# A change to a kernel

A Trainium2 kernel in Tile. Each change is traced through the code before it is run; then its result is given, and at the end why.

## The inputs

From the reference program:

~~~python
D_MODEL = 1024
BATCH = 1
SEQ = 512
DEPTH = 2
GRID_W = 64
CTX_LEN = 256
MIX_WIDTH = D_MODEL
F_GROUPS = 4
F_CH = MIX_WIDTH // 2 // F_GROUPS
F_WIDTH = F_GROUPS * F_CH
H_DIFF = 4
DH = MIX_WIDTH // 2 // H_DIFF // 2
DV = 2 * DH
QK_WIDTH = H_DIFF * 2 * DH
ATT_WIDTH = H_DIFF * DV
F0 = 0
Q0 = F0 + F_WIDTH
K0 = Q0 + QK_WIDTH
V0 = K0 + QK_WIDTH
G0 = V0 + ATT_WIDTH
EVEN_IN = G0 + MIX_WIDTH
CONV_WIDTH = MIX_WIDTH
CONV_K = 3
ODD_IN = 4 * CONV_WIDTH
N_EVEN = (DEPTH + 1) // 2
N_ODD = DEPTH // 2
ROPE_BASE = 10000.0
Q_BLOCK = 128
EPS = 1e-6
ATTN_SCALE = DH ** -0.5
HEAD_DIM = 64
A_HEADS = 8
A_KV = 2
B_HEADS = 8
B_KV = 2
C_HEADS = 16
D_FF = 2816
WINDOW = 128
NA_KH = 8
NA_KW = 16
ROPE_THETA = 10000.0
EVEN_IN_2 = (A_HEADS + 2 * A_KV + B_HEADS + 2 * B_KV) * HEAD_DIM
EVEN_OUT = (A_HEADS + B_HEADS) * HEAD_DIM
ODD_IN_2 = 3 * C_HEADS * HEAD_DIM
ODD_OUT = C_HEADS * HEAD_DIM
NEG_INF = -1e30
_drawn_inputs = setup_inputs
def setup_inputs(seed=0):
    out = dict(first_inputs(seed))
    for name, value in second_inputs(seed + 1).items():
        if name != "x":
            out[name + "_2"] = value
    return out
def setup_inputs(seed=0):
    import zlib
    import numpy as np
    out = dict(_drawn_inputs(seed))
    spreads = {}
    factors = {'even_q_norm': 8.0,
     'even_k_norm': 8.0,
     'even_lambda_q1': 8.0,
     'even_subln': 6.927,
     'mix_norm_2': 2.692,
     'a_q_norm_2': 8.0,
     'a_k_norm_2': 8.0,
     'b_sink_2': 64.0,
     'c_rel_bias_2': 7.107}
    for name, (base, spread) in spreads.items():
        noise = np.random.default_rng([zlib.crc32(name.encode()), seed]).standard_normal(out[name].shape)
        drawn = base * np.exp(spread * noise) if base else spread * noise
        out[name] = __import__('jax').numpy.asarray(drawn.astype(out[name].dtype))
    for name, factor in factors.items():
        out[name] = (out[name] * factor).astype(out[name].dtype)
    return out
~~~

## The kernel

This version passes the check below. Parts that the changes do not touch are left out, as marked.

~~~python
import math
from contextlib import ExitStack
from itertools import chain
import numpy as np
import concourse.bass as bass
import concourse.tile as tile
from concourse import mybir
F32 = mybir.dt.float32
F32R = mybir.dt.float32r
I32 = mybir.dt.int32
AF = mybir.ActivationFunctionType
ALU = mybir.AluOpType
# ... lines 13 to 16 left out
S = 512
SC = 256
GRID_W = 64
def f32(ap):
    return ap.bitcast(F32)
class Kernel:
# ... lines 23 to 28 left out
        self.filler = iter(())
        self.xs = []
    def pool(self, es, name, bufs=1, **k):
        if "space" not in k:
            k["reuse_waits"] = "tile"
        return es.enter_context(self.tc.tile_pool(name=name, bufs=bufs, **k))
    def P2(self, name="p2"):
        return self.pp.tile([128, 1024], F32, tag="p", name=name, bufs=2)
    def PQ(self, name):
        return self.pq.tile([128, 1024], F32, tag="q", name=name, bufs=1)
# ... lines 39 to 49 left out
        return self.pp.tile([128, S], F32, tag="s", name=name, bufs=1)
    def PX(self, name):
        self.turn ^= 1
        return self.pp.tile([128, S], F32, tag="gs"[self.turn], name=name, bufs=1)
    def chunk(self, src, n=1024, eng=None):
        nc = self.nc
        eng = eng or nc.vector
        raw = self.wp.tile([128, 1024], F32, tag="raw", name="raw", bufs=3)
        nc.sync.dma_start(raw[:, :n], src)
        h = self.wp.tile([128, 1024], F32R, tag="wh", name="wh", bufs=3)
        lo = self.wp.tile([128, 1024], F32R, tag="wl", name="wl", bufs=3)
        nc.scalar.copy(h[:, :n], raw[:, :n])
        eng.tensor_tensor(lo[:, :n], raw[:, :n], f32(h[:, :n]), ALU.subtract)
        return h, lo
    def mm3g(self, ps, ah, al, bh, bl, start, stop):
        t = self.nc.tensor
        t.matmul(ps, ah, bh, start=start, stop=False)
        yield
        t.matmul(ps, ah, bl, start=False, stop=False)
        yield
        t.matmul(ps, al, bh, start=False, stop=stop)
        yield
    def mm3(self, *a):
        for _ in self.mm3g(*a):
            pass
    def fill(self, n):
        for _ in range(n):
            next(self.filler, None)
    def drain(self):
        for _ in self.filler:
            pass
    def rsqrt(self, pool, out, v, scale, tag, act=False):
        nc = self.nc
        shape = [int(s) for s in out.shape]
# ... lines 84 to 107 left out
    def setup(self):
        nc, ctx = self.nc, self.ctx
        self.cp = self.pool(ctx, "const")
        self.pp = self.pool(ctx, "psum", bufs=4, space=PSUM)
        self.pq, self.n_pq, self.pq_stack = None, 0, ctx.enter_context(ExitStack())
        self.q_banks()
        self.wp = self.pool(ctx, "weights", bufs=3)
        self.npool = self.pool(ctx, "norm")
        cp = self.cp
        self.cols = cp.tile([128, 161], F32, name="cols")
        nc.sync.dma_start(self.cols, self.d["cols"])
        self.ones = cp.tile([128, 128], F32, name="ones")
# ... lines 120 to 122 left out
        self.ident = self.load_const(cp, "ident", (128, 128))
        self.adc = cp.tile([128, 96], F32, name="adc")
        self.lam = cp.tile([128, 1], F32, name="lam")
    def X(self, m):
        return self.xs[m // 4][:, m % 4]
    def x_half(self, i):
# ... lines 129 to 131 left out
        self.xs.append(t)
    def col(self, i):
        return self.cols[:, i:i + 1]
    def norm_tiles(self):
        xh = self.npool.tile([128, 8, S], F32R, tag="xh", name="xh")
        xl = self.npool.tile([128, 8, S], F32R, tag="xl", name="xl")
        return xh, xl
    def sumsq(self, acc, src, m, eng=None):
        nc = self.nc
        if m == 0:
            nc.scalar.activation(acc, src, AF.Square)
        else:
            sq = self.npool.tile([128, S], F32, tag="sq", name="sq", bufs=2)
            w = int(src.shape[-1])
            nc.scalar.activation(sq[:, :w], src, AF.Square)
            (eng or nc.gpsimd).tensor_tensor(acc, acc, sq[:, :w], ALU.add)
    def norm_in(self, g0):
        nc = self.nc
        xh, xl = self.norm_tiles()
        acc = self.npool.tile([128, S], F32, tag="acc", name="acc")
        def one(m):
            g = self.col(g0 + m)
            x = self.X(m)
            nc.scalar.activation(xh[:, m], x, AF.Identity, scale=g)
# ... lines 156 to 169 stand in the diff
        return r
    def norm_cols(self, pool, acc, n, scale, tag, act=False, ps=None):
        nc = self.nc
        ps = ps or self.P1("ps_c")
# ... lines 174 to 188 stand in the diff
    def norm_R(self, acc, n=S, scale=1.0 / 1024.0, r=None):
        if r is None:
            r = self.norm_cols(self.npool, acc, n, scale, "rn")
        return self.norm_bcast(self.norm_diag(r, n), n)
    def ffn(self, f, xh, xl, acc, nxt, permute=False):
        nc = self.nc
        gu, dn = self.d["ffn_gu"], self.d["ffn_dn"]
        with ExitStack() as es:
            ap = self.pool(es, f"act{f}")
            ah = ap.tile([128, 22, S], F32R, name="ah")
            al = ap.tile([128, 22, S], F32R, name="al")
            for j in range(22):
                ps = self.P3("gu")
                for part in range(2):
                    wh, wl = self.chunk(gu[f, j, part])
                    for k in range(8):
                        s = slice(k * 128, k * 128 + 128)
                        self.mm3(ps[:, part * S:part * S + S], wh[:, s], wl[:, s], xh[:, k], xl[:, k], k == 0, k == 7)
                if j == 0:
                    Rb = self.norm_R(acc)[:, None, :].to_broadcast([128, 2, S])
# ... lines 209 to 212 left out
                nc.scalar.copy(ah[:, j], gs[:, 1])
                nc.vector.tensor_tensor(al[:, j], gs[:, 1], f32(ah[:, j]), ALU.subtract)
            for m in range(8):
                ps = self.PX("dn")
                for c, n in ((0, 8), (8, 8), (16, 6)):
                    wh, wl = self.chunk(dn[f, m][:, c * 128:(c + n) * 128], n * 128)
# ... lines 219 to 221 left out
                if permute:
                    xn = ap.tile([128, 8, 8, 8], F32, tag="perm", name="perm")
# ... lines 224 to 231 left out
    def _layer0(self):
# ... lines 233 to 236 left out
        ch = cc.tile([128, 8, SC], F32R, name="ch")
        cl = cc.tile([128, 8, SC], F32R, name="cl")
        xh, xl = self.norm_tiles()
# ... lines 240 to 249 left out
        with ExitStack() as es:
# ... lines 251 to 256 left out
            def project_u():
                raw = []
# ... lines 259 to 261 left out
            def project_q():
                raw = []
                yield from self.l0_project(2, raw, xh, xl)
                st["q"] = self.l0_evac(re, raw, "qr")
            def project_v():
                raw = []
# ... lines 268 to 279 left out
            self.drain()
            qr = st["q"]
            self.filler = project_v()
            uh, ul = st["u"]
            dh, dl = qs("dh"), qs("dl")
            wh, wl = self.l0_dft_tables(dh, dl)
            for g in range(4):
                self.fill(2)
# ... lines 288 to 290 left out
                self.fill(14)
                self.l0_dft_channels(wh, wl, ab, fo[:, g])
                if g == 0:
                    self.ada_out(0)
                    self.ada_acc(ra, 1)
            q1, q2 = [None, None], [None, None]
            for half in range(2):
                q1[half], q2[half] = qs("q1"), qs("q2")
            for i in range(4):
                hl = self.l0_post(re, qr[:, i], rs[:, i], tabs, i, True)
                if i == 1:
                    self.ada_out(1)
                    self.ada_acc(ra, 2)
                for half in range(2):
                    maps = range(4 * half, 4 * half + 4)
# ... lines 306 to 312 stand in the diff
        with ExitStack() as es:
            rf = self.pool(es, "l0attn")
            yh, yl, head = self.l0_attention(rf, q1, q2, ks, st["v"], xh, xl, fo, qs, gate_w)
        self.x_half(1)
        right_b.close()
        acc = self.l0_out(yh, yl, head)
        right.close()
        return acc
    def l0_start(self, rc, xh, xl, ch, cl, raw):
        nc, d = self.nc, self.d
        sc = self.cp.tile([128, 8, 2], F32, name="silu_c")
        nc.scalar.activation(sc, self.cols[:, 64:80].rearrange("p (k v) -> p k v", v=2), AF.Silu)
# ... lines 325 to 330 left out
        def load(i):
            w = rc.tile([128, 8, S], F32, tag="adw", name="adw", bufs=3)
            for k in range(0, 8, 2):
                nc.sync.dma_start(w[:, k:k + 2], d["ada0"][i, :, k:k + 2])
            ada.append(w)
        def params(i):
            pr = self.pp.tile([128, S], F32, tag="g", name="ada", bufs=1)
            for k in range(8):
                nc.tensor.matmul(pr[0:2], sc[:, k], ada[i][:, k], start=k == 0, stop=k == 7)
                if k == 7:
                    rows = rc.tile([2, S], F32, tag="rows", name="rows", bufs=2)
                    nc.scalar.copy(rows, pr[0:2])
                    ada[i] = rows
                yield
        def columns(i):
            rows = ada[i]
            pt = self.P1("adat")
            for j in range(4):
                nc.tensor.transpose(pt[:, 2 * j:2 * j + 2], rows[:, j * 128:j * 128 + 128], self.ident[0:2, 0:2])
            for m in (2 * i, 2 * i + 1):
                o = m % 2 * 4
                nc.vector.tensor_tensor(mod[:, m], pt[:, o:o + 4].rearrange("p (s v) -> p s v", v=2),
                                        self.cols[:, 16 + m:32 + m:8, None].to_broadcast([128, 2, 2]), ALU.add)
                nc.vector.tensor_scalar(G[:, m], mod[:, m, 1], 1.0, self.col(m), ALU.add, ALU.mult)
        def modulation(i):
# ... lines 356 to 415 stand in the diff
        ps = self.pp.tile([128, S], F32, tag=tag, name="adar", bufs=1)
        for j in range(4):
            nc.tensor.matmul(ps[:, j:j + 1], self.ada_sums[:, j * 128:j * 128 + 128], self.one_col, start=True, stop=True)
        g = slice(group * 4, group * 4 + 4)
        nc.vector.tensor_tensor(self.adc[:, g], ps[:, 0:4], self.cols[:, 32 + group * 4:36 + group * 4], ALU.add)
# ... lines 421 to 436 stand in the diff
                for n, (ah, al, i) in enumerate(toks):
                    t = slice(i * 128, i * 128 + 128)
                    yield from self.mm3g(ps[n // 2][:, (n % 2) * 512:(n % 2) * 512 + 512], ah[:, kk, t], al[:, kk, t],
                                         wh[:, s], wl[:, s], kk == 0, kk == 7)
    def l0_evac(self, pool, raw, name):
        out = pool.tile([128, 2 * len(raw), S], F32, tag="l0raw", name=name)
        for i, ps in enumerate(raw):
            self.evac(out[:, 2 * i:2 * i + 2], ps[:, :].rearrange("p (a c) -> p a c", a=2))
        return out
    def l0_evac_split(self, raw, h, lo):
        nc = self.nc
        for i, ps in enumerate(raw):
            v = ps[:, :].rearrange("p (a c) -> p a c", a=2)
            t = slice(2 * i, 2 * i + 2)
            nc.scalar.copy(h[:, t], v)
            nc.vector.tensor_tensor(lo[:, t], v, f32(h[:, t]), ALU.subtract)
    def rope_tables(self, pool, g0):
# ... lines 454 to 458 left out
        tabs = [self.npool.tile([128, 2, 4, 64], F32, tag="R", name="tabq"),
                self.npool.tile([128, 2, 4, 64], F32, tag="sq", name="tabk", bufs=2)]
# ... lines 461 to 466 left out
    def head_rs(self, pool, raw, nt, nh):
        nc = self.nc
        ss = pool.tile([128, 6, 8], F32, tag="ss", name="ss")
        step = 3 if nt == 6 else 2
        for i in range(0, nt, step):
            sq = pool.tile([128, 1536], F32, tag="hl", name="sqh", bufs=2)
# ... lines 473 to 478 left out
    def rope(self, pool, xs, cos, sin, eng=None):
# ... lines 480 to 483 left out
        for n, (x, c, s) in enumerate(zip(xs, cos, sin)):
            shape = [int(v) for v in x.shape]
# ... lines 486 to 503 left out
    def token_split(self, pool, y, nh, both, bufs=2):
# ... lines 505 to 530 left out
    def l0_dft_tables(self, dh, dl):
        nc, d = self.nc, self.d
        for i in range(2):
            raw = self.wp.tile([128, 1024], F32, tag="raw", name="raw", bufs=3)
# ... lines 535 to 541 left out
        ps = self.PX("dft1")
# ... lines 543 to 546 left out
        A = ps[:, :].rearrange("p (a n) -> p a n", a=2)
# ... lines 548 to 565 left out
    def l0_attention(self, rf, q1, q2, ks, v, xh, xl, fo, qs, gate_w):
        nc, d = self.nc, self.d
        NK = SC + S
        st, head = {}, []
        yh, yl = [None, None], [None, None]
# ... lines 571 to 589 left out
        def combine(u):
# ... lines 591 to 595 left out
            nc.vector.scalar_tensor_tensor(p0, p0, sm[:, 2:3], p1, ALU.mult, ALU.subtract)
        def transposed(u):
            p = st.pop(("p", u, 0))
            if u % 2 == 0:
                st["a", u // 2] = rf.tile([128, 6, 256], F32, tag="at", name="at", bufs=2)
            at = st["a", u // 2]
            pt = self.PQ("at")
            for kt in range(6):
                nc.tensor.transpose(pt[:, kt * 128:kt * 128 + 128], p[:, kt * 128:kt * 128 + 128], self.ident)
            nc.scalar.copy(at[:, :, u % 2 * 128:u % 2 * 128 + 128], pt[:, 0:NK].rearrange("p (k q) -> p k q", k=6))
        def values(pair):
            h, qp = divmod(pair, 2)
            at = st.pop(("a", pair))
            po = self.P1("av")
            for kt in range(6):
                nc.tensor.matmul(po[:, 0:256], v[:, kt, h * 128:h * 128 + 128], at[:, kt], start=kt == 0, stop=kt == 5)
                if kt % 2:
                    yield
            o = rf.tile([128, 256], F32, tag="o", name="o", bufs=2)
            nc.scalar.copy(o, po[:, 0:256])
            sq = rf.tile([128, 256], F32, tag="osq", name="osq")
            nc.scalar.activation(sq, po[:, 0:256], AF.Square)
# ... lines 618 to 624 stand in the diff
            R = self.norm_bcast(st.pop(("dg", pair)), 256)
            yy = y[:, h, qp * 256:qp * 256 + 256]
            nc.vector.scalar_tensor_tensor(o, o, self.sub4, R[:, :256], ALU.mult, ALU.mult)
            nc.vector.tensor_tensor(yy, yy, o, ALU.mult)
        def split(half, m, src):
# ... lines 630 to 636 stand in the diff
                ps = self.pp.tile([128, S], F32, tag="g", name="gate", bufs=1)
                wh, wl = w
                if n < 7:
                    w = self.chunk(d["w_g0"][order[n + 1]], eng=nc.gpsimd)
                for k in range(8):
                    s = slice(k * 128, k * 128 + 128)
                    yield from self.mm3g(ps, wh[:, s], wl[:, s], xh[:, k], xl[:, k], k == 0, k == 7)
                sg = self.npool.tile([128, S], F32, tag="sq", name="sg", bufs=2) if m < 4 else y[:, m - 4]
                with self.tc.high_priority():
                    nc.scalar.activation(sg, ps, AF.Tanh, scale=0.5)
                    nc.vector.scalar_tensor_tensor(sg, sg, 1.0, ps, ALU.add, ALU.mult)
                if m < 4:
# ... lines 649 to 668 stand in the diff
                for m in range(2):
                    split(1, m, y[:, m])
                self.filler = out()
                self.fill(9)
            if s < 16 and not even and 0 <= pair - 1:
                subln(pair - 1)
            if s >= 16 and even:
                subln(pair - 1)
            if s == 16:
                split(1, 2, y[:, 2])
            if s in (1, 6, 11):
                self.ada_out(2 + s // 5)
            if s in (2, 7, 12):
                self.ada_acc(rf, 3 + s // 5)
            if s == 17:
                self.ada_out(5)
            av = values(pair) if even and 0 <= pair < 8 else iter(())
# ... lines 686 to 689 left out
            self.fill(fills[0])
            next(av, None)
            if not even and 0 <= pair < 8:
                subln_rows(pair)
            if 0 <= s - 2 < 16:
                transposed(s - 2)
            self.fill(fills[1])
            next(av, None)
            if s < 16:
                scores(s, 1)
            next(av, None)
            self.fill(fills[2])
            next(av, None)
        self.drain()
        split(1, 3, y[:, 3])
        return yh, yl, head
# ... lines 706 to 749 stand in the diff
                    for part in range(2):
                        wh, wl = self.chunk(d["w_in1"][j, 2 * pair + part])
                        for k in range(8):
                            s = slice(k * 128, k * 128 + 128)
                            self.mm3(p[:, part * S:part * S + S], wh[:, s], wl[:, s], xh[:, k], xl[:, k], k == 0, k == 7)
                    ps.append(p)
                u = us[j % 2]
                cg = lp.tile([128, S], F32, tag="cg", name="cg", bufs=2)
                nc.scalar.copy(cg, ps[0][:, 0:S])
                nc.vector.tensor_tensor(u[:, 1:S + 1], cg, ps[0][:, S:2 * S], ALU.mult)
                w = [self.col(81 + 3 * j + t) for t in range(3)]
                cv = lp.tile([128, S], F32, tag="cvs", name="cvs", bufs=2)
                nc.vector.tensor_scalar(cv, u[:, 0:S], w[0], None, ALU.mult)
                nc.vector.scalar_tensor_tensor(cv, u[:, 1:S + 1], w[1], cv, ALU.mult, ALU.add)
                nc.vector.scalar_tensor_tensor(cv, u[:, 2:S + 2], w[2], cv, ALU.mult, ALU.add)
                sg = lp.tile([128, S], F32, tag="sgc", name="sgc", bufs=2)
# ... lines 766 to 768 left out
                nc.scalar.copy(yh[:, j], cv)
                nc.vector.tensor_tensor(yl[:, j], cv, f32(yh[:, j]), ALU.subtract)
            nxt = self.norm_in(105)
            self.w_out(d["w_out1"], lambda k: (yh[:, k], yl[:, k]), lambda m: self.adc[:, 24 + m:25 + m], nxt[3])
        return nxt
    def w_out(self, w, y, gate, one):
        nc = self.nc
        for m in range(8):
            ps = self.P3("wo")
            wh, wl = self.chunk(w[m])
# ... lines 779 to 784 left out
    def even(self, xh, xl, acc):
        with self.tc.manual_schedule(engines={mybir.EngineType.PE}):
            return self._even(xh, xl, acc)
    def _even(self, xh, xl, acc):
        nc, d = self.nc, self.d
        es = ExitStack()
# ... lines 791 to 793 left out
        rb = self.npool.tile([128, 2, 4, 64], F32, tag="sq", name="rope1", bufs=2)
# ... lines 795 to 810 left out
            out = ep.tile([128, S], F32, tag="raw", name="rawh", bufs=2)
# ... lines 812 to 815 left out
        def head_norm(v, nh):
            sq = ep.tile([128, 2, 4, 64], F32, tag="t1", name="sqh", bufs=2)
# ... lines 818 to 823 left out
        def post(kind, hf, tp, ps):
            tt = slice(2 * tp, 2 * tp + 2)
            cols = slice(tp * 256, tp * 256 + 256)
# ... lines 827 to 834 left out
            raw = scaled(ps, r[1] if kind == "qb" else r[0], tp)
# ... lines 836 to 881 left out
        for n in range(10):
# ... lines 883 to 886 left out
            self.drain()
        mask = self.npool.tile([128, S], F32, tag="acc", name="mask")
        nc.sync.dma_start(mask[:, 0:384], d["win_mask"])
        self.filler = chain(*(unit(n, *units[n]) for n in (10, 11)))
        qq = [qs[i] for i in (("qa", 0), ("qa", 1), ("qb", 0), ("qb", 1))]
        nxt = self.even_attention(ep, qq, kk, vv, mask, sink, turns[8:10], slot)
# ... lines 893 to 895 left out
    def even_attention(self, ep, qs, kk, vv, mask, sink, turns, slot):
        nc, d = self.nc, self.d
        st = {}
# ... lines 899 to 907 left out
        def scores(u):
# ... lines 909 to 912 left out
            for i in range(2):
                n = 2 * qp + i
                lo, hi = span(u, i)
# ... lines 916 to 920 left out
            with self.tc.high_priority():
                if u < 16:
                    nc.vector.tensor_reduce(sm[:, 0:2], ps[:, :].rearrange("p (a k) -> p a k", a=2), AX.X, ALU.max, negate=True)
                    src = [ps[:, 0:S], ps[:, S:2 * S]]
                else:
                    for i in range(2):
                        n = 2 * qp + i
                        lo, hi = span(u, i)
# ... lines 929 to 934 left out
                    src = [p[:, 0, 0:(span(u, 0)[1] - span(u, 0)[0]) * 128], p[:, 1, 0:(span(u, 1)[1] - span(u, 1)[0]) * 128]]
# ... lines 936 to 948 left out
        def turn(u):
# ... lines 950 to 952 left out
            todo = [(i, (kb - span(u, i)[0]) * 128) for kb, qq in blocks(u) for i in qq]
            for n in range(0, len(todo), 4):
# ... lines 955 to 958 left out
                src, dst = slice(0, len(part) * 128), slice(n * 128, (n + len(part)) * 128)
# ... lines 960 to 962 left out
        def values(u):
# ... lines 964 to 978 left out
            e, pair = hd % 2, hd // 2
            if hd % 4 == 0:
                outs.append(slot("o"))
            oo = outs[pair // 2][:, pair % 2]
            if e == 0:
                st["of"] = self.npool.tile([128, S], F32, tag="dg", name="o")
            o = st["of"]
            lo = ep.tile([64, S], F32, tag="raw", name="avlo", bufs=2)
            nc.scalar.copy(lo, po[64:128])
            nc.vector.tensor_tensor(o[64 * e:64 * e + 64], po[0:64], lo, ALU.add)
            if e == 1:
                nc.scalar.copy(oo[:, 0], o)
                nc.vector.tensor_tensor(oo[:, 1], o, f32(oo[:, 0]), ALU.subtract)
        def out_half(half, m, ps):
            wh, wl = self.chunk(d["w_out2"][m, :, half * S:half * S + S], S, nc.vector if half else nc.gpsimd)
            for k in range(4):
                s = slice(k * 128, k * 128 + 128)
                oo = outs[2 * half + k // 2][:, k % 2]
                yield from self.mm3g(ps, wh[:, s], wl[:, s], oo[:, 0], oo[:, 1], k == 0, k == 3)
# ... lines 998 to 1004 stand in the diff
            fills = 11 if s < 3 else 1 + s % 2 if s < 31 else 3
            if s == 3:
                self.drain()
            tr = turn(s - 3) if 0 <= s - 3 < 32 else iter(())
            next(tr, None)
            self.fill(fills)
            if s < 32:
                scores(s)
            self.fill(fills)
            next(tr, None)
            if s in (1, 3):
                turns[s // 2]()
            self.fill(fills)
            if 0 <= s - 5 < 32:
                values(s - 5)
        self.drain()
        self.q_banks()
        nxt = self.norm_in(113)
        for m in range(8):
            ps = self.P3("wo")
            for _ in out_half(1, m, ps[:, 0:S]):
                pass
            nxt[3](m)
        return nxt
# ... lines 1029 to 1033 left out
    def _odd(self, xh, xl, acc):
        nc, d = self.nc, self.d
        es = ExitStack()
# ... lines 1037 to 1041 left out
        def load(n):
            if n < len(units):
                kind, j, part = units[n]
                if kind == "qk":
                    weights[n] = [self.chunk(d["w_qk3"][j, part])]
                elif part == 0:
                    weights[n] = weights[n + 1] = [self.chunk(d["w_v3"][j, c]) for c in range(2)]
        def unit(n):
# ... lines 1050 to 1057 left out
            else:
                steps = chain(*(self.mm3g(ps[:, i * 256:i * 256 + 256], xh[:, k, t], xl[:, k, t],
                                          w[k // 4][0][:, c], w[k // 4][1][:, c], k == 0, k == 7)
                                for i in range(2) for k in range(8)
                                for t in (slice((2 * part + i) * 128, (2 * part + i) * 128 + 128),)
                                for c in (slice(k % 4 * 256, k % 4 * 256 + 256),)))
                for _ in steps:
                    next(steps)
                    yield
            post = queries_keys if kind == "qk" else values_of
            if "R" in norm:
                post(j, part, ps)
            else:
                ready.append((post, j, part, ps))
        def queries_keys(j, part, ps):
            src = op.tile([128, S], F32, tag="qkn", name="qkn")
            t = op.tile([128, 2, S], F32R, tag="qk"[part], name="qk"[part], bufs=2)
            if part == 0:
                nc.vector.scalar_tensor_tensor(src[:, ::-1], ps, 0.125, norm["R"], ALU.mult, ALU.mult)
            else:
                nc.vector.tensor_tensor(src, ps, norm["R"], ALU.mult)
            for e in range(2):
                a, b = slice(64 * e, 64 * e + 64), slice(64 - 64 * e, 128 - 64 * e)
                nc.scalar.copy(t[a, e], src[a])
                nc.vector.tensor_tensor(t[b, e], src[a], f32(t[a, e]), ALU.subtract)
# ... lines 1083 to 1090 stand in the diff
                vs[j] = op.tile([128, 7, 4, 128], F32R, tag="v", name="v", bufs=2)
            v = vs[j]
            for i in range(2):
                src = ps[:, i * 256:i * 256 + 256].rearrange("p (h e) -> p h e", e=64)
                t = 2 * part + i
                rr = norm["r"][:, t:t + 1]
                nc.scalar.activation(v[:, t, :, 0:64], src, AF.Copy, scale=rr)
                nc.vector.scalar_tensor_tensor(v[:, t, :, 64:128], src, rr, f32(v[:, t, :, 0:64]), ALU.mult, ALU.subtract)
            if part == 1:
                nc.sync.dma_start(f32(v[0:64, 4:7]), f32(v[64:128, 0:3]))
                nc.sync.dma_start(f32(v[64:128, 4:7]), f32(v[0:64, 1:4]))
        st, outs = {}, []
        def bias(hd):
            bt = op.tile([128, 3, 256], F32, tag="bt", name="bt")
            b = d["rel_bias"]
            for g in range(3):
                for half in range(2):
                    off = 32 - 8 * g + 8 * half
                    src = bass.AP(tensor=b.tensor, offset=b[hd, off:off + 1].offset, ap=[[32, 8], [1, 8], [1, 256]])
                    nc.sync.dma_start(bt[64 * half:64 * half + 64, g], src)
            bm = op.tile([128, 4, 256], F32, tag="bm", name="bm")
            for t in range(4):
                nc.gpsimd.tensor_tensor(bm[:, t].rearrange("p (b a c) -> p b a c", b=4, a=8),
                                        bt[:, (t + 1) // 2].rearrange("p (a b c) -> p b a c", b=4, a=8),
                                        mask[:, t, :, None, :].to_broadcast([128, 4, 8, 8]), ALU.add)
# ... lines 1116 to 1137 left out
        def turn(hd):
# ... lines 1139 to 1141 left out
            for h in range(2):
# ... lines 1143 to 1146 left out
                src, n = pt[:, :].rearrange("p (k q) -> p k q", k=4), slice(4 * h, 4 * h + 4)
# ... lines 1148 to 1150 left out
        def values(hd):
# ... lines 1152 to 1157 left out
            if e == 0:
                outs.append(op.tile([128, 2, S], F32R, name=f"oo{j}"))
# ... lines 1160 to 1163 left out
            lo = self.npool.tile([64, 4, 128], F32, tag="sq", name="avlo", bufs=2)
# ... lines 1165 to 1171 left out
        def out_half(half, m, ps):
            wh, wl = self.chunk(d["w_out3"][m, :, half * S:half * S + S], S)
            for k in range(4):
                s = slice(k * 128, k * 128 + 128)
                oo = outs[4 * half + k]
                yield from self.mm3g(ps, wh[:, s], wl[:, s], oo[:, 0], oo[:, 1], k == 0, k == 3)
            nc.vector.tensor_tensor(self.X(m), ps, self.X(m), ALU.add)
# ... lines 1179 to 1184 left out
        self.filler = chain(*(unit(n) for n in range(len(units))),
                            *(out_half(0, m, self.PX("wo")) for m in range(8)))
# ... lines 1187 to 1189 left out
        dg = self.norm_diag(norm["r"], S)
        self.fill(20)
        norm["R"] = self.norm_bcast(dg, ps=self.PT("ps_r"))
        for post, *a in ready:
            post(*a)
        self.fill(52)
        for s in range(17):
            tr = turn(s - 1) if s else iter(())
            n = 9 if s < 13 else 6
            if s < 16:
                scores(s)
                if s < 15:
                    bias(s + 1)
            self.fill(n)
            next(tr, None)
            self.fill(n)
            next(tr, None)
            self.fill(2 * n)
            if s:
                values(s - 1)
        self.drain()
        self.q_banks()
        nxt = self.norm_in(129)
        for m in range(8):
            ps = self.P3("wo")
            for _ in out_half(1, m, ps[:, 0:S]):
                pass
# ... lines 1217 to 1234 stand in the diff
            for m in range(8):
                nc.sync.dma_start(self.out[:, m], self.X(m))
        cols = self.layer0()
        if upto == 1:
            return dump()
        xh, xl, acc, _ = self.layer1(cols)
        if upto == 2:
            return dump()
        for f in range(4):
            if f % 2 == 0:
                nxt = self.norm_in(137 + 4 * f) if upto > 3 + f // 2 * 3 else None
# ... lines 1246 to 1258 stand in the diff
            xh, xl, acc, _ = nxt
            if f == 0:
                xh, xl, acc, _ = self.even(xh, xl, acc)
                if upto == 4:
                    return dump()
            elif f == 2:
                xh, xl, acc, _ = self.odd(xh, xl, acc)
                if upto == 7:
                    return dump()
        self.final(acc)
def _constants():
    t = np.arange(S)
    out = {"ident": np.eye(128)}
# ... lines 1272 to 1297 left out
        st = np.clip(cq - 8, 0, GRID_W - 16)[:, None, None]
# ... lines 1299 to 1364 left out
def build(nc, arrays, upto=99):
# ... lines 1366 to 1378 left out
~~~

## The check

Each version is built for the chip and then run in the instruction-level simulator with its race detector on. The run must end, and the outputs must be finite and agree with the reference within bounds. A version can fail by a data race, a semaphore race, a deadlock, NaN or inf, wrong values, a read of memory that it has not written, or a refusal by the build. The simulator fills memory that was never written with NaN and refuses most reads of bytes that still belong to an earlier tile. Tile gives a tile its slot at its first write; tiles of one tag take their slots in the order in which the code first writes them, while other ready work may be reordered; a deadlock over slots is found when the kernel is built. The race detector takes semaphore waits and drains, with what follows from them, as order. Queue order serves between TensorE's matmuls and transposes, except in the row-tile case below; on another engine it does not order a compute instruction's write after an earlier compute instruction's read, whatever the distance. It also counts as data races, when nothing orders them, two engines on one PSUM bank and 32-partition quadrant, reads included; two matmuls from different row tiles of one tiling mode into one bank and quadrant; and two Pool instructions in which different Q7 cores both read or both write the same 16 partitions, the cores being counted from each operand's start partition. A wait on an engine's compute instruction covers its earlier compute instructions. Most reads of SBUF or PSUM bytes last written under another tensor's name are refused, padding included.

## Change 1, to the kernel above

~~~diff
--- before.py
+++ after.py
@@ -156,14 +156,18 @@
             nc.vector.scalar_tensor_tensor(xl[:, m], x, g, f32(xh[:, m]), ALU.mult, ALU.subtract)
             self.sumsq(acc, x, m)
         return xh, xl, acc, one
-    def cols_add(self, ps, src, m):
-        nc = self.nc
-        n = int(src.shape[-1])
+    def cols_add(self, ps, src, n):
+        nc = self.nc
         sq = self.npool.tile([128, S], F32, tag="sq", name="sq", bufs=2)
-        nc.scalar.activation(sq[:, :n], src, AF.Square)
-        for i in range(n // 128):
-            nc.tensor.matmul(ps[:, i:i + 1], sq[:, i * 128:i * 128 + 128], self.one_col,
-                             start=m + i == 0, stop=m == 7 and i == n // 128 - 1)
+        if n == 0:
+            self.sq_acc = self.npool.tile([128, S], F32, tag="acc", name="acc")
+        nc.scalar.activation(self.sq_acc if n == 0 else sq, src, AF.Square)
+        if 0 < n < 6:
+            nc.gpsimd.tensor_tensor(self.sq_acc, self.sq_acc, sq, ALU.add)
+        for t in ([self.sq_acc] if n == 5 else []) + ([sq] if n > 5 else []):
+            for i in range(4):
+                nc.tensor.matmul(ps[:, i:i + 1], t[:, i * 128:i * 128 + 128], self.one_col,
+                                 start=n + i == 5, stop=n == 7 and i == 3)
     def cols_rsqrt(self, pool, ps, n, scale, tag, act=False):
         r = pool.tile([128, n // 128], F32, tag=tag, name="rcol")
         self.rsqrt(pool, r, ps[:, 0:n // 128], scale, tag, act)
@@ -174,15 +178,22 @@
         for i in range(n // 128):
             nc.tensor.matmul(ps[:, i:i + 1], acc[:, i * 128:i * 128 + 128], self.one_col, start=True, stop=True)
         return self.cols_rsqrt(pool, ps, n, scale, tag, act)
-    def norm_diag(self, r, n, tag="dg", pool=None):
-        dg = (pool or self.npool).tile([128, n], F32, tag=tag, name="dg")
-        for i in range(n // 128):
-            self.nc.vector.tensor_scalar(dg[:, i * 128:i * 128 + 128], self.ident, r[:, i:i + 1], None, ALU.mult)
+    def norm_diag(self, r, n, tag="dg", pool=None, pieces=False):
+        if pieces:
+            dg = [pool.tile([128, 128], F32, name=f"dg{i}") for i in range(n // 128)]
+        else:
+            dg = (pool or self.npool).tile([128, n], F32, tag=tag, name="dg")
+            dg = [dg[:, i:i + 128] for i in range(0, n, 128)]
+        for i, t in enumerate(dg):
+            self.nc.vector.tensor_scalar(t, self.ident, r[:, i:i + 1], None, ALU.mult)
         return dg
-    def norm_bcast(self, dg, n=S, tag="R", pool=None, ps=None):
+    def norm_bcast(self, dg, n=S, tag="R", pool=None, ps=None, direct=False):
         nc = self.nc
         ps = ps or self.P1("ps_r")
-        nc.tensor.matmul(ps[:, :n], self.ones, dg[:, :n], start=True, stop=True)
+        for i in range(0, n, 128):
+            nc.tensor.matmul(ps[:, i:i + 128], self.ones, dg[i // 128], start=True, stop=True)
+        if direct:
+            return ps
         R = (pool or self.npool).tile([128, n], F32, tag=tag, name="R")
         nc.scalar.copy(R, ps[:, :n])
         return R
@@ -306,7 +317,7 @@
                     for q, off in ((q1, 0), (q2, 64)):
                         self.fill(5)
                         self.transposes(hl, off, q[half], slice(i * 128, i * 128 + 128), maps)
-            gate_w = self.chunk(self.d["w_g0"][4], eng=nc.gpsimd)
+            gate_w = self.chunk(self.d["w_g0"][0], eng=nc.gpsimd)
             self.drain()
         left.close()
         self.x_half(0)
@@ -356,60 +367,72 @@
             for m in (2 * i, 2 * i + 1):
                 for src, R, hh, ll, v in ((x0, Rs[0], xh, xl, 0), (c0, Rs[1], ch, cl, 1)):
                     self.modulate(src[:, m], R, hh[:, m], ll[:, m], G[:, m, v:v + 1], mod[:, m, 0, v:v + 1])
-        load(0)
-        load(1)
         for m in range(0, 8, 2):
             nc.sync.dma_start(x0[:, m:m + 2], d["xT"][:, m:m + 2])
         nc.sync.dma_start(c0, d["ctxT"])
+        load(0)
+        pre = [self.chunk(d["w_in0"][0, 0])]
+        load(1)
         load(2)
+        pre.append(self.chunk(d["w_in0"][0, 1]))
         load(3)
+        dg = []
         self.filler = chain(*(params(i) for i in range(4)))
-        self.fill(10)
-        columns(0)
-        self.fill(6)
-        dg = []
         for src, n in ((x0, S), (c0, SC)):
             acc = rc.tile([128, n], F32, name=f"acc{n}")
             for m in range(8):
                 self.sumsq(acc, src[:, m], m, nc.vector)
+            self.fill(3)
             dg.append(self.norm_diag(self.norm_cols(rc, acc, n, 1.0 / 1024.0, f"rn{n}", True), n, f"dg{n}", rc))
-        columns(1)
+        self.fill(2)
         Rs = [self.norm_bcast(dg[0], S, "R", rc), self.norm_bcast(dg[1], SC, "R2", rc)]
+        columns(0)
         self.fill(8)
-        params3 = self.filler
-        key = self.l0_project(0, raw, xh, xl, ch, cl)
+        pars = self.filler
+        key = self.l0_project(0, raw, xh, xl, ch, cl, pre)
         for i in range(4):
             modulation(i)
             self.filler = key
             self.fill(18)
-            if i in (0, 2):
-                columns(2 + i // 2)
+            if i < 3:
+                columns(i + 1)
             self.fill(18)
-            if i == 1:
-                self.filler = params3
-                self.drain()
+            if i < 2:
+                self.filler = pars
+                self.fill(8)
         self.filler = key
         self.drain()
-    def modulate(self, x, R, h, lo, g, sh, t=None):
+    def modulate(self, x, R, h, lo, g, sh, t=None, pool=False):
         nc = self.nc
         t = x if t is None else t
         nc.vector.scalar_tensor_tensor(t, x, g, R, ALU.mult, ALU.mult)
         nc.scalar.activation(h, t, AF.Identity, bias=sh)
-        nc.vector.scalar_tensor_tensor(lo, t, sh, f32(h), ALU.add, ALU.subtract)
+        if pool:
+            nc.scalar.activation(t, t, AF.Identity, bias=sh)
+            nc.gpsimd.tensor_tensor(lo, t, f32(h), ALU.subtract)
+        else:
+            nc.vector.scalar_tensor_tensor(lo, t, sh, f32(h), ALU.add, ALU.subtract)
     def ada_acc(self, pool, group, bufs=2):
         nc, d = self.nc, self.d
         acc = self.npool.tile([128, S], F32, tag="acc", name="adacc")
-        now = self.tc.cur_priority
-        self.tc.cur_priority = now + 200
         for k in range(8):
-            w = pool.tile([128, S], F32, tag="araw", name="araw", bufs=bufs)
-            nc.sync.dma_start(w, d["ada1"][group, k])
+            if pool is None:
+                if k % 2 == 0:
+                    two = self.wp.tile([128, 1024], F32, tag="raw", name="raw", bufs=3)
+                    nc.sync.dma_start(two[:, :].rearrange("p (a c) -> p a c", a=2), d["ada1"][group, k:k + 2].rearrange("a p c -> p a c"))
+                w = two[:, k % 2 * S:k % 2 * S + S]
+            else:
+                w = pool.tile([128, S], F32, tag="araw", name="araw", bufs=bufs)
+                nc.sync.dma_start(w, d["ada1"][group, k])
             s = self.silu_c[:, k, 0:1]
-            if k == 0:
+            if pool is None:
+                nc.scalar.activation(acc if k == 0 else w, w, AF.Identity, scale=s)
+                if k > 0:
+                    nc.gpsimd.tensor_tensor(acc, acc, w, ALU.add)
+            elif k == 0:
                 nc.vector.tensor_scalar(acc, w, s, None, ALU.mult)
             else:
                 nc.vector.scalar_tensor_tensor(acc, w, s, acc, ALU.mult, ALU.add)
-        self.tc.cur_priority = now
         self.ada_sums = acc
     def ada_out(self, group, tag="s"):
         nc = self.nc
@@ -421,16 +444,16 @@
         if group in (4, 5):
             n = group * 4 - 16
             nc.vector.scalar_tensor_tensor(self.adc[:, g], self.adc[:, g], 1.0, self.cols[:, 8 + n:12 + n], ALU.add, ALU.mult)
-    def l0_project(self, grp, ps, xh, xl, ch=None, cl=None):
+    def l0_project(self, grp, ps, xh, xl, ch=None, cl=None, pre=()):
         toks = [(xh, xl, i) for i in range(4)]
         if ch is not None:
             toks = [(ch, cl, i) for i in range(2)] + toks
         ps += [self.P3("proj") for _ in range(len(toks) // 2)]
-        w = self.chunk(self.d["w_in0"][grp, 0])
+        w = list(pre)
         for c in range(4):
-            wh, wl = w
-            if c < 3:
-                w = self.chunk(self.d["w_in0"][grp, c + 1])
+            while len(w) < min(c + 2, 4):
+                w.append(self.chunk(self.d["w_in0"][grp, len(w)]))
+            wh, wl = w[c]
             for k in range(2):
                 kk = 2 * c + k
                 s = slice(k * 512, k * 512 + 512)
@@ -618,7 +641,7 @@
             st["o", pair] = o, sq
         def subln_rows(pair):
             o, sq = st["o", pair]
-            st["dg", pair] = self.norm_diag(self.norm_cols(rf, sq, 256, 1.0 / 128.0, "rl"), 256)
+            st["dg", pair] = self.norm_diag(self.norm_cols(rf, sq, 256, 1.0 / 128.0, "rl", pair > 5), 256)
         def subln(pair):
             h, qp = divmod(pair, 2)
             o, sq = st.pop(("o", pair))
@@ -630,7 +653,7 @@
             nc.scalar.copy(yh[half][:, m], src)
             nc.vector.tensor_tensor(yl[half][:, m], src, f32(yh[half][:, m]), ALU.subtract)
         def gates():
-            order = (4, 0, 5, 1, 6, 2, 7, 3)
+            order = (0, 4, 1, 5, 2, 6, 3, 7)
             yh[0], yl[0] = qs("yh"), qs("yl")
             w = gate_w
             for n, m in enumerate(order):
@@ -649,20 +672,24 @@
                     nc.vector.tensor_tensor(fo[:, m], fo[:, m], sg, ALU.mult)
                     split(0, m, fo[:, m])
         def out():
-            for m in range(3):
-                if m % 2 == 0:
+            for n in range(8):
+                m = n // 2 + (0 if n % 2 else 4)
+                if n in (0, 4):
                     pair = self.P2("wo")
-                head.append((pair[:, m % 2 * S:m % 2 * S + S], *self.chunk(d["w_out0"][m])))
-            for k in (0, 1, 2, 4, 5, 3, 6):
-                s = slice(k * 128, k * 128 + 128)
-                for pm, wh, wl in head:
-                    yield from self.mm3g(pm, wh[:, s], wl[:, s], yh[k // 4][:, k % 4], yl[k // 4][:, k % 4], k == 0, False)
-            head.append((pair[:, S:2 * S],))
+                ps = pair[:, n // 2 % 2 * S:n // 2 % 2 * S + S] if m > 3 else self.pp.tile([128, S], F32, tag="g", name="wo", bufs=1)
+                wh, wl = self.chunk(d["w_out0"][m, :, 0:S], S)
+                for k in range(4):
+                    s = slice(k * 128, k * 128 + 128)
+                    yield from self.mm3g(ps, wh[:, s], wl[:, s], yh[0][:, k], yl[0][:, k], k == 0, k == 3 and m < 4)
+                if m > 3:
+                    head.append(ps)
+                else:
+                    nc.vector.scalar_tensor_tensor(self.X(m), ps, self.adc[:, m:m + 1], self.X(m), ALU.mult, ALU.add)
         self.filler = gates()
         for s in range(21):
             even = s % 2 == 0
             pair = s // 2 - 2
-            fills = ((0, 4, 4) if even else (5, 6, 5)) if s < 16 else (4, 4, 5)
+            fills = ((0, 0, 8) if even else (8, 8, 0)) if s < 16 else (6, 6, 5)
             if s == 16:
                 self.drain()
                 yh[1], yl[1] = qs("yh"), qs("yl")
@@ -706,44 +733,59 @@
     def l0_out(self, yh, yl, head):
         nc, d = self.nc, self.d
         cols = self.P1("ps_c")
-        if True:
-            for m in range(10):
-                if m < 8:
-                    if m in (4, 6):
-                        pair = self.PQ("wo") if m == 4 else self.P2("wo")
-                    if m < 3:
-                        ps, wh, wl = head[m]
-                    else:
-                        ps = head[3][0] if m == 3 else pair[:, m % 2 * S:m % 2 * S + S]
-                        wh, wl = self.chunk(d["w_out0"][m])
-                    for k in range(7 if m < 3 else 0, 8):
-                        s = slice(k * 128, k * 128 + 128)
-                        self.mm3(ps, wh[:, s], wl[:, s], yh[k // 4][:, k % 4], yl[k // 4][:, k % 4], k == 0, k == 7)
-                    x = self.X(m)
-                    nc.vector.scalar_tensor_tensor(x, ps, self.adc[:, m:m + 1], x, ALU.mult, ALU.add)
-                if m > 1:
-                    self.cols_add(cols, self.X(m - 2), m - 2)
+        order = (4, 5, 6, 7, 0, 1, 2, 3)
+        def mms(n):
+            if n < 4:
+                ps = head[n]
+            elif n == 4:
+                ps = self.pp.tile([128, S], F32, tag="g", name="wo", bufs=1)
+            else:
+                ps = (self.PQ("wo") if n == 5 else self.P2("wo"))[:, 0:S]
+            wh, wl = self.chunk(d["w_out0"][order[n], :, S:2 * S], S)
+            for k in range(4):
+                s = slice(k * 128, k * 128 + 128)
+                self.mm3(ps, wh[:, s], wl[:, s], yh[1][:, k], yl[1][:, k], k == 0 and n > 3, k == 3)
+            return ps
+        def add(n, ps):
+            x, m = self.X(order[n]), order[n]
+            nc.vector.scalar_tensor_tensor(x, ps, self.adc[:, m:m + 1], x, ALU.mult, ALU.add)
+        todo = []
+        for n in range(8):
+            todo.append((n, mms(n)))
+            if n > 3 or n % 2:
+                for a in todo:
+                    add(*a)
+                todo = []
+            if n == 3:
+                self.cols_add(cols, self.X(order[0]), 0)
+                self.cols_add(cols, self.X(order[1]), 1)
+            elif n > 3:
+                self.cols_add(cols, self.X(order[n - 2]), n - 2)
+        for n in (6, 7):
+            self.cols_add(cols, self.X(order[n]), n)
         return cols
     def layer1(self, cols):
         nc, d = self.nc, self.d
-        R = self.norm_R(None, r=self.cols_rsqrt(self.npool, cols, S, 1.0 / 1024.0, "rn", True))
+        r = self.cols_rsqrt(self.npool, cols, S, 1.0 / 1024.0, "rn", True)
         xh, xl = self.norm_tiles()
         with ExitStack() as es:
             lp = self.pool(es, "conv")
+            R = self.norm_bcast(self.norm_diag(r, S, pool=lp, pieces=True), direct=True)
             yh = lp.tile([128, 8, S], F32R, name="yh")
             yl = lp.tile([128, 8, S], F32R, name="yl")
             for m in range(8):
-                xn = lp.tile([128, S], F32, tag="xn", name="xn", bufs=2)
-                self.modulate(self.X(m), R, xh[:, m], xl[:, m], self.adc[:, 16 + m:17 + m], self.adc[:, 8 + m:9 + m], xn)
-            for g in (6, 7):
-                self.ada_acc(lp, g, 4)
-                self.ada_out(g)
+                xn = lp.tile([128, S], F32, tag="xn", name="xn", bufs=4)
+                self.modulate(self.X(m), R, xh[:, m], xl[:, m], self.adc[:, 16 + m:17 + m], self.adc[:, 8 + m:9 + m], xn, m % 2)
             us = []
             for i in range(2):
                 u = lp.tile([128, S + 2], F32, name=f"u{i}")
-                nc.vector.memset(u, 0.0)
+                nc.gpsimd.memset(u, 0.0)
                 us.append(u)
             for j in range(8):
+                if j in (2, 4):
+                    self.ada_acc(None, 5 + j // 2)
+                if j in (3, 5):
+                    self.ada_out(5 + j // 2)
                 ps = []
                 for pair in range(2):
                     p = self.P3("cv")
@@ -998,7 +1040,8 @@
             nc.vector.tensor_tensor(self.X(m), ps, self.X(m), ALU.add)
         def first_half():
             for m in range(8):
-                yield from out_half(0, m, self.pp.tile([128, S], F32, tag="g", name="wo", bufs=1))
+                one = m % 2 or s < 31
+                yield from out_half(0, m, self.pp.tile([128, S], F32, tag="g", name="wo", bufs=1) if one else self.P2("wo")[:, 0:S])
         for s in range(37):
             if s == 20:
                 self.filler = first_half()
@@ -1083,8 +1126,10 @@
             qk[j, part] = t
             if part == 1:
                 x = op.tile([128, 2, S], F32R, tag="k2", name="k2", bufs=2)
-                nc.sync.dma_start(f32(x[0:64]), f32(t[64:128]))
-                nc.sync.dma_start(f32(x[64:128]), f32(t[0:64]))
+                for e in range(2):
+                    a, b = slice(64 * e, 64 * e + 64), slice(64 - 64 * e, 128 - 64 * e)
+                    nc.scalar.copy(x[b, e], src[a])
+                    nc.gpsimd.tensor_tensor(x[a, e], src[a], f32(t[a, e]), ALU.subtract)
                 qk[j, 2] = x
         def values_of(j, part, ps):
             if part == 0:
@@ -1217,18 +1262,34 @@
             nxt[3](m)
         es.close()
         return nxt
-    def final(self, acc):
-        nc = self.nc
-        R = self.norm_R(acc)
-        for m in range(8):
-            y = self.npool.tile([128, S], F32, tag="sq", name="fin", bufs=2)
-            nc.vector.scalar_tensor_tensor(y, self.X(m), self.col(153 + m), R, ALU.mult, ALU.mult)
-            nc.sync.dma_start(self.out[:, m], y)
+    def final_step(self, cols, m):
+        nc = self.nc
+        x = self.X(m)
+        self.cols_add(cols, x, m)
+        if m == 5:
+            nc.scalar.activation(self.warm, self.sq_acc[:, 0:1], AF.Sqrt)
+        nc.scalar.activation(x, x, AF.Identity, scale=self.col(153 + m))
+    def final(self, cols):
+        nc = self.nc
+        with ExitStack() as es:
+            fp = self.pool(es, "final")
+            r = self.cols_rsqrt(fp, cols, S, 1.0 / 1024.0, "rn", True)
+            ps = self.norm_bcast(self.norm_diag(r, S, pool=fp, pieces=True), direct=True)
+            R = fp.tile([128, S], F32, name="Rf")
+            nc.scalar.copy(R, ps)
+            for n, m in enumerate((0, 1, 2, 3, 4, 5, 6, 7)):
+                y = fp.tile([128, S], F32, name=f"y{m}")
+                if n % 3 == 2:
+                    nc.gpsimd.tensor_tensor(y, self.X(m), R, ALU.mult)
+                else:
+                    nc.vector.tensor_tensor(y, self.X(m), ps, ALU.mult)
+                (nc.scalar if n % 2 else nc.sync).dma_start(self.out[:, m], y)
     def run(self, upto=99):
         nc = self.nc
         self.setup()
         self.one_col = self.cp.tile([128, 1], F32, name="one_col")
         nc.vector.memset(self.one_col, 1.0)
+        self.warm = self.cp.tile([128, 1], F32, name="warm")
         self.sub4 = self.cp.tile([128, 1], F32, name="sub4")
         nc.vector.tensor_scalar(self.sub4, self.col(80), 0.5 * (1.0 - (0.8 - 0.6 * math.exp(-0.3 * 0))), None, ALU.mult)
         def dump():
@@ -1246,13 +1307,9 @@
             elif f == 1:
                 nxt = self.norm_in(121)
             else:
-                nxt = (None, None, self.npool.tile([128, S], F32, tag="acc", name="acc"), None)
-            last = f == 3
-            if last:
-                a3 = nxt[2]
-                step = lambda m: self.sumsq(a3, self.X(m), m)
-            else:
-                step = nxt[3] if nxt else (lambda m: None)
+                c3 = self.P2("ps_c")
+                nxt = (None, None, c3, lambda m: self.final_step(c3, m))
+            step = nxt[3] if nxt and upto != (3, 5, 6, 8)[f] else (lambda m: None)
             self.ffn(f, xh, xl, acc, step, permute=f == 1)
             if upto == (3, 5, 6, 8)[f]:
                 return dump()
~~~

### Trace

1. The main hunks in diff order.
- `cols_add`: tag "acc" running sum on Pool, matmuls only from n = 5.
- `norm_diag`/`norm_bcast`: list of 128-column pieces, one matmul each, optional direct PSUM result.
- `gate_w`: first gate chunk is now 0.
- `l0_start`: DMA order, two `pre` chunks, fill counts, `columns` order.
- `modulate`/`ada_acc`: ScalarE plus Pool variants, `raw` tiles as source, priority offset removed.
- `l0_project`: list of chunks.
- Gates and `out`: new orders and fills, four heads in two P2 tiles.
- `l0_out`, `layer1`: new order; `R` in PSUM; groups 6 and 7 moved into the j loop.
- `first_half`: some P2 tiles.
- `queries_keys`: two DMAs replaced by ScalarE copies and Pool subtracts on 64 partitions.
- `final_step`, `final`, `run`: column sums in a P2 tile `c3`, eight output tiles.

2. `cols_add`: is every square counted once? n = 0 writes `sq_acc`; n = 1..5 add into it. At n = 5 four matmuls run with `start=n + i == 5`, so only i = 0 starts. The Trainium skill's PSUM page says a first matmul clears the whole bank's bits, so columns 1..3 overwrite. n = 6 and 7 add `sq`, and stop falls at n = 7, i = 3. All eight terms are present.

3. `norm_bcast`: four start matmuls hit one bank. Each piece is a complete group, and clearing bits leaves data, so earlier columns stay. Callers pass `norm_diag` lists: 4 entries for S, 2 for 256. Direct `ps` is one PSUM input beside an SBUF `x`, which VectorE may take.

4. `l0_start`: are parameters ready when `columns` needs them? fill(3), fill(3), fill(2) make 8, and the rows copy runs before the eighth yield, so `columns(0)` has its rows. fill(8) completes params(1). At i = 0, `columns(1)` runs, then 8 fills finish params(2). At i = 1, `columns(2)`, then params(3). At i = 2, `columns(3)`. `modulation(i)` follows `columns(i)` each time. `load(3)` waits for the "adw" slot of load(0), released by params(0), which of the loads needs only load(0). Chunks: at c = 1 three are live, which the three buffers hold; the fourth at c = 2 needs w[0], whose matmuls are earlier. No cycle.

5. Gates: is `y[:, 0]` written before `subln(0)`? `subln(0)` comes at s = 7. Gate m = 4 is second and needs 49 calls. Fills in s = 0..6 are 4 × 8 + 3 × 16 = 80. For m = 5, 97 calls against 128 by s = 11. For m = 6, 145 against 176 by s = 15. m = 7 is finished by the drain at 16. Each precedes its read.

6. `out` and `l0_out`: n = 0, 2, 4, 6 give m = 4..7, each half of two P2 tiles; each half is one bank. n = 1, 3, 5, 7 give m = 0..3 in tag "g", added at once to X(0..3), which `x_half(0)` already created. In `l0_out` heads continue with start false, then m = 0..3 start anew on columns S:2S. n = 6 and 7 take P2 slots freed by the adds after n = 1 and n = 3. `cols_add` calls run 0,1 at n = 3, then 2,3,4,5, then 6,7. `cols` is first written at index 5, with no other tag "s" tile between.

7. `layer1`: groups are 5 + 2//2 = 6 and 5 + 4//2 = 7, with outputs at j = 3 and 5, before `adc[:, 24 + m]` is read. The "acc" slot moves from `sq_acc` to group 6 to group 7 to `norm_in(105)`, each after its last matmul. Pool reads `t`, `h` and `w` in SBUF from partition 0. Space shrinks: `xn` grows 4 KiB, `dg` adds 2 KiB, four "araw" tiles of 2 KiB leave.

8. `final`: `c3` is created before `ffn(3)`, yet its first write is at m = 5 of the down loop, where tiles come from `PX`. It therefore does not hold a slot against "gu". `warm` reads `sq_acc` after n = 5 created it. Pool reads `R` in SBUF, VectorE reads `ps`. Output is x · gain · R.

9. `first_half`: at s = 31 an even m takes P2. Its slot's earlier score tile is released by other engines' reads of earlier matmuls, so PE order has no cycle.

10. `queries_keys`, values: the old DMAs gave x[b, e] = t[a, e] and x[a, e] = t[b, e]. The new lines give rounded src[a] and src[a] − t[a, e]. They agree, and all bytes of `x` are written.

11. `queries_keys`, engine: `nc.gpsimd.tensor_tensor(x[a, e], src[a], f32(t[a, e]), ALU.subtract)`. For e = 0 operands start at 0: cores 0..3 on partitions 0–63. For e = 1 all three start at 64; the check counts cores from the operand's start, so core 0 takes 64–79 and core 3 takes 112–127. Which Pool neighbours touch those partitions with other cores? `bias` runs `nc.gpsimd.tensor_tensor(bm[:, t]...)` on 128 partitions, where core 4 takes 64–79 and core 7 takes 112–127. Both instructions read and both write these groups, by different cores.

12. Is there a wait between them? `bias(s + 1)` is emitted for s = 0..14, and units holding `queries_keys` run from the same loop's fills. The subtract waits on ScalarE's `t` and on the `k2` slot's readers; `bm` depends on `bt`, `mask` and its own readers. No tile is shared, so no data dependency between the two is printed. The Trainium skill's GPSIMD page says consecutive Pool instructions are not a barrier between cores. The old DMAs had no such access. The check's wording names partitions, not bytes; whether the detector also asks for the same bytes is not shown, and the bytes here differ.

13. The values, slots and PSUM banks check out on the printed lines. The one open place is the e = 1 Pool subtract at partition 64 against full-width Pool work, which matches the check's stated Pool race. The expected failure is a data race there; a pass remains possible if the detector demands common bytes or left-out lines supply a wait.

Verdict before the run: it fails with a data race (chance of passing: 42 in 100).

### Result

The version passed the check.

## Why change 1 passed

A near version was refused by the build:

~~~text
ValueError: I-3080: Engine Pool is invalid for TensorScalarPtr instruction. Must be DVE. A scalar_tensor_tensor runs only on the Vector engine (DVE), and the compiler refuses the program. Use nc.vector.scalar_tensor_tensor
  line 1420, in build: Kernel(ctx, tc, d, out).run(upto)
  line 1295, in run: xh, xl, acc, _ = self.layer1(cols)
  line 771, in layer1: self.modulate(self.X(m), R, xh[:, m], xl[:, m], self.adc[:, 16 + m:17 + m], self.adc[:, 8 + m:9 + m], xn,
  line 410, in modulate: (eng or nc.vector).scalar_tensor_tensor(lo, t, sh, f32(h), ALU.add, ALU.subtract)
~~~

From that version to this one:

~~~diff
--- before.py
+++ after.py
@@ -403,14 +403,17 @@
         self.filler = key
         self.drain()
-    def modulate(self, x, R, h, lo, g, sh, t=None, eng=None):
+    def modulate(self, x, R, h, lo, g, sh, t=None, pool=False):
         nc = self.nc
         t = x if t is None else t
         nc.vector.scalar_tensor_tensor(t, x, g, R, ALU.mult, ALU.mult)
         nc.scalar.activation(h, t, AF.Identity, bias=sh)
-        (eng or nc.vector).scalar_tensor_tensor(lo, t, sh, f32(h), ALU.add, ALU.subtract)
-    def ada_acc(self, pool, group, bufs=2, eng=None):
+        if pool:
+            nc.scalar.activation(t, t, AF.Identity, bias=sh)
+            nc.gpsimd.tensor_tensor(lo, t, f32(h), ALU.subtract)
+        else:
+            nc.vector.scalar_tensor_tensor(lo, t, sh, f32(h), ALU.add, ALU.subtract)
+    def ada_acc(self, pool, group, bufs=2):
         nc, d = self.nc, self.d
         acc = self.npool.tile([128, S], F32, tag="acc", name="adacc")
-        eng = eng or nc.vector
         for k in range(8):
             if pool is None:
@@ -423,8 +426,12 @@
                 nc.sync.dma_start(w, d["ada1"][group, k])
             s = self.silu_c[:, k, 0:1]
-            if k == 0:
-                eng.tensor_scalar(acc, w, s, None, ALU.mult)
+            if pool is None:
+                nc.scalar.activation(acc if k == 0 else w, w, AF.Identity, scale=s)
+                if k > 0:
+                    nc.gpsimd.tensor_tensor(acc, acc, w, ALU.add)
+            elif k == 0:
+                nc.vector.tensor_scalar(acc, w, s, None, ALU.mult)
             else:
-                eng.scalar_tensor_tensor(acc, w, s, acc, ALU.mult, ALU.add)
+                nc.vector.scalar_tensor_tensor(acc, w, s, acc, ALU.mult, ALU.add)
         self.ada_sums = acc
     def ada_out(self, group, tag="s"):
@@ -769,6 +776,5 @@
             for m in range(8):
                 xn = lp.tile([128, S], F32, tag="xn", name="xn", bufs=4)
-                self.modulate(self.X(m), R, xh[:, m], xl[:, m], self.adc[:, 16 + m:17 + m], self.adc[:, 8 + m:9 + m], xn,
-                              nc.gpsimd if m % 2 else None)
+                self.modulate(self.X(m), R, xh[:, m], xl[:, m], self.adc[:, 16 + m:17 + m], self.adc[:, 8 + m:9 + m], xn, m % 2)
             us = []
             for i in range(2):
@@ -778,5 +784,5 @@
             for j in range(8):
                 if j in (2, 4):
-                    self.ada_acc(None, 5 + j // 2, eng=nc.gpsimd)
+                    self.ada_acc(None, 5 + j // 2)
                 if j in (3, 5):
                     self.ada_out(5 + j // 2)
~~~

The near version sent the subtract of `modulate` to Pool as `(eng or nc.vector).scalar_tensor_tensor(lo, t, sh, f32(h), ALU.add, ALU.subtract)`. The build refused it: a `scalar_tensor_tensor` "runs only on the Vector engine (DVE)". That rule comes from the message.

This version splits the work. ScalarE adds the shift in place, `nc.scalar.activation(t, t, AF.Identity, bias=sh)`, and Pool does only `nc.gpsimd.tensor_tensor(lo, t, f32(h), ALU.subtract)`, a form the kernel already ran on Pool in `sumsq`. The in-place write also follows the read of `t` that makes `h`, so `h` is not shifted twice. `ada_acc` holds the same illegal form in the near version, but the build stopped in `modulate`; its refusal there is not run. Here ScalarE scales `w` and Pool adds.

PSUM stays off Pool too: in `layer1` `R` is the direct PSUM result, read only by `nc.vector.scalar_tensor_tensor(t, x, g, R, ALU.mult, ALU.mult)`, and `final` gives Pool the SBUF copy `R`. That GpSimd cannot access PSUM is the Trainium skill's rule, on its PSUM page.

In `queries_keys` the new Pool subtract on 64 partitions shares no bytes with `bm`, and the simulator reported no race.

On a chip. No chip run of this version is shown, and a pass in the simulator leaves that open.

The trace in hindsight. Step 13 forecast wrongly, from a gap in step 12; step 11's count of the cores stands. Step 12 wrote "whether the detector also asks for the same bytes is not shown", and step 13 still forecast a race. The subtract writes `x` from tag "k2" while `bias` writes `bm`, so no byte is common, but the check's wording counts shared partitions; whether the bytes or a wait kept the detector silent is not printed.

Step 12 looked only for a shared tile and left out that the ScalarE and VectorE work between such instructions may bring waits, which the check takes as order; the order Tile gave them is not printed.

Step 7 passed the Pool operands by memory and partition, but never asked whether the instruction itself is legal on Pool, which is what the near version broke. Step 8's "does not hold a slot" agrees with the first-write rule, but its "after n = 5 created it" is false: `cols_add` creates `sq_acc` at n = 0, and n = 5 only adds the last term into it.

To carry over. When elementwise work moves to Pool, check each instruction's form for that engine: here `scalar_tensor_tensor` was refused and `tensor_tensor` on SBUF operands built. Before forecasting a Pool race over shared partitions, follow the waits that other engines' work may put between the two instructions.
